# Two-layer transformer encoder with mixed attention heads and gated feed-forward blocks

A Trainium2 kernel in raw Bass, and a series of changes to it. Each change is traced through the code, then its result is given.

The kernel runs two encoder layers on 256 tokens, each with an input projection, two of four kinds of attention head, an output projection, and gate, up and down projections. SyncE streams weights in units into a four-slot ring; ScalarE writes the `w_hi` part, VectorE writes the remainder `w_lo`, and TensorE forms three products per chunk into the PSUM pairs of `ACC`. The input activations are transposed by TensorE into the two banks of `t_bank` and split the same way into `xt_hi` and `xt_lo`, while GpSimd computes the reciprocal norms and keeps the residual in `x_res`. Each engine has its own program, and counted semaphores such as `hi_ready`, `lo_ready`, `unit_used`, `t_hi` and `t_read` order them. ScalarE and VectorE run their attention work `LEAD` = 3 units behind the weight splits.

## The inputs

The reference program's inputs, by name, type and shape:

~~~text
x: float32 [1, 256, 2048]
attn_norm: float32 [2, 2048]
ffn_norm: float32 [2, 2048]
ab_w_in: float32 [1, 2048, 4608]
ab_w_out: float32 [1, 2048, 2048]
a_q_norm: float32 [1, 128]
a_k_norm: float32 [1, 128]
a_rpb: float32 [1, 8, 15, 31]
b_q_norm: float32 [1, 128]
b_k_norm: float32 [1, 128]
cd_w_in: float32 [1, 2048, 5120]
cd_w_out: float32 [1, 2048, 2048]
c_q_norm: float32 [1, 128]
c_k_norm: float32 [1, 128]
c_sink: float32 [1, 12]
d_q_norm: float32 [1, 128]
d_k_norm: float32 [1, 128]
w_gate: float32 [2, 2048, 5632]
w_up: float32 [2, 2048, 5632]
w_down: float32 [2, 5632, 2048]
~~~

## The kernel

This version passes the check below. Parts that the changes do not touch are left out, as marked.

~~~python
from contextlib import ExitStack
import concourse.bass as bass
from concourse import mybir
F32 = mybir.dt.float32
F32R = mybir.dt.float32r
BF16 = mybir.dt.bfloat16
ALU = mybir.AluOpType
ACT = mybir.ActivationFunctionType
AX = mybir.AxisListType
P = 128
SEQ = 256
TOK = SEQ // P
D_MODEL = 2048
FFN = 5632
DH = 128
N = 512
KC = D_MODEL // P
HC = FFN // P
XT = D_MODEL // N
HT = FFN // N
EPS = 1e-6
SCALE = DH ** -0.5
RING = 4
LEAD = RING - 1
UC = 2
KU = KC // UC
DOWN_UNITS = [(k, 2) for k in range(0, 20, 2)] + [(k, 1) for k in range(20, 24)] + [(k, 2) for k in range(24, HC, 2)]
DU = len(DOWN_UNITS)
assert DU % RING == 0 and KU % RING == 0 and sum(n for _, n in DOWN_UNITS) == HC
AB_TILES = [(8, "kv_b", 0), (6, "q_b", 0), (7, "q_b", 4), (0, "q_a", 0), (2, "k_a", 0), (4, "v_a", 0),
            (1, "q_a", 4), (3, "k_a", 4), (5, "v_a", 4)]
CD_TILES = [(8, "k_d", 0), (5, "q_d", 0), (6, "q_d", 4), (7, "q_d", 8), (3, "k_c", 0), (4, "v_c", 0),
            (0, "q_c", 0), (1, "q_c", 4), (2, "q_c", 8), (9, "v_d", 0)]
AB_ITEMS = ([("b", h, 25 + 3 * h, 30 + 3 * h, 32 + 3 * h) for h in range(8)]
            + [("a", h, t, t + 4, t + 6) for h, t in enumerate((50, 53, 56, 59, 72, 73, 74, 75))])
CD_ITEMS = ([("d", s, 43 + 4 * s, 48 + 4 * s, pv) for s, pv in enumerate((82, 83, 84, 87))]
            + [("c", h, t, t + 4, pv) for h, (t, pv) in enumerate(
                ((63, 69), (65, 71), (67, 73), (69, 75), (71, 77), (73, 79), (74, 80), (75, 81),
                 (79, 85), (81, 86), (82, 88), (83, 89)))])
AB_CHUNKS = list(range(8, 16)) + list(range(8))
CD_CHUNKS = list(range(8)) + list(range(12, 16)) + list(range(8, 12))
CHUNK_OF = {"a": 0, "b": 8, "c": 0, "d": 12}
MASK_OF = {"c": 0, "d": 1}
OUT_UNITS = [(n, k) for half in range(2) for n in range(2) for k in range(4 * half, 4 * half + 4)]
OUT_UNITS += [(n, k) for n in range(2, XT) for k in range(KU)]
OUT_END = [max(i for i, (tile, _) in enumerate(OUT_UNITS) if tile == n) for n in range(XT)]
PAIR_UNITS = 2 * KU
class Mixer:
    def __init__(self, layer, tiles, items, chunks, fills, heads_before, qk_before, finished_before, last_users):
# ... lines 50 to 67 left out
        for p in self.qk_tiles:
            if tiles[p][1][0] == "q" or tiles[p][1] == "k_a":
                self.finish_rank[p] = finished_before + len(self.finish_rank)
        self.pv = sorted(range(len(items)), key=lambda n: (items[n][4], n))
        self.pv_rank = {n: r for r, n in enumerate(self.pv)}
        self.banks, self.bank_waits = [], []
# ... lines 74 to 85 left out
    def exp_tick(self, n):
        kind, _, at, *_ = self.items[n]
        return at + (3 if kind == "d" else 2)
    def qk_tick(self, p, after):
        return KU * (p + 1) + after
    def raw_stage(self, p):
        return 3 * (self.qk_rank[p] % 2)
    def block_tick(self, p):
        kind = self.tiles[p][1]
        return self.qk_tick(p, {"q_a": 1, "q_c": 1, "k_c": 3, "k_d": 3}.get(kind, 2))
# ... lines 96 to 122 left out
    def __init__(self, eng, sem):
        self.eng, self.sem, self.n = eng, sem, 0
# ... lines 125 to 128 left out
def encoder(nc, x, attn_gain, ffn_gain, ab_w_in, ab_w_out, a_gain, a_bias, b_gain, cd_w_in, cd_w_out,
            cd_gain, cd_gain_rot, sink, w_gate, w_up, w_down, ident, ident16, masks, axial, partial, out):
    ph, mixers, n_units = plan()
    with ExitStack() as ctx:
        def sb(name, shape, dt=F32, c=ctx):
            return c.enter_context(nc.sbuf_tensor(name, shape, dt))
        def sem(name):
            return ctx.enter_context(nc.semaphore(name))
        psum = ctx.enter_context(nc.psum_tensor("psum", [P, 8, N], F32))
        ACC = [psum[:, 0:2, :], psum[:, 2:4, :]]
        SCORES = 2
        TBANK = 5
        OBANK = 7
# ... lines 142 to 163 left out
        sb("front_pad", [P, 32])
        x_res = sb("x_res", [P, TOK, D_MODEL])
        xt_hi = sb("xt_hi", [P, KC, SEQ], F32R)
        xt_lo = sb("xt_lo", [P, KC, SEQ], F32R)
        w_raw = sb("w_raw", [P, RING, UC, N])
        w_hi = sb("w_hi", [P, RING, UC, N], F32R)
        w_lo = sb("w_lo", [P, RING, UC, N], F32R)
        stage = [sb(f"stage{k}", [P, TOK, N]) for k in range(4)]
        probs = sb("probs", [P, 3, TOK, SEQ])
        turn_sb = sb("turn_sb", [P, 4, SEQ])
# ... lines 174 to 196 left out
            sb("cd_pad1", [P, KC, SEQ], c=cd)
            qt_d = sb("qt_d", [P, 3, TOK, 4, P], c=cd)
            d_pt = sb("d_pt", [P, 4, TOK, SEQ], c=cd)
            cd_pt = sb("cd_pt", [P, 2, TOK, SEQ], c=cd)
            partial_sb = sb("partial_sb", [P, 4, 2, TOK, 32], c=cd)
            cd_gain_sb = sb("cd_gain_sb", [P, 4, DH], c=cd)
        ht_hi = sb("ht_hi", [P, HC, SEQ], F32R)
        ht_lo = sb("ht_lo", [P, HC, SEQ], F32R)
        cd_rot_sb = sb("cd_rot_sb", [P, 4, 2, 32])
        x_loaded = [sem(f"x_loaded{j}") for j in range(XT)]
        ident_loaded = sem("ident_loaded")
        const_loaded = sem("const_loaded")
        const2_loaded = sem("const2_loaded")
        cd_const_loaded = sem("cd_const_loaded")
        bias_loaded = [sem(f"bias_loaded{k}") for k in range(2)]
        w_loaded = [sem(f"w_loaded{s}") for s in range(RING)]
        hi_ready = sem("hi_ready")
        lo_ready = sem("lo_ready")
        unit_used = sem("unit_used")
        acc_done = [sem("acc0_done"), sem("acc1_done")]
        acc_free = [sem("acc0_free"), sem("acc1_free")]
# ... lines 218 to 246 left out
        def t_bank(f):
            return psum[:, TBANK + f % 2, :].rearrange("p (c t) -> p c t", c=2)
        def wait_read(eng, *fills):
            for f in fills:
                eng.wait_ge(t_read[f % 2], f // 2 + 1)
        def o_bank():
            return psum[:, OBANK, 0:SEQ]
        def heads_of(s, n):
            return s[:, :, 0:n * DH].rearrange("p t (h d) -> p t h d", d=DH)
        def keys_tensor(kind):
            return {"kv_b": kt_b, "k_a": kt_a, "k_c": kt_c, "k_d": kt_d}[kind]
        def query_tile(kind, h0):
            return {"q_b": qt_b, "q_a": qt_a, "q_c": qt_c, "q_d": qt_d}[kind][:, h0 // 4]
        def query(kind, h, tok):
            return {"a": qt_a, "b": qt_b, "c": qt_c, "d": qt_d}[kind][:, h // 4, tok, h % 4, :]
        def keys(kind, h):
            kt = {"a": kt_a, "b": kt_b, "c": kt_c, "d": kt_d}[kind]
            return kt[:, h // 4, :, :, h % 4, :].rearrange("p a t i -> p t a i")
        def query_scale(m, kind, h):
            return q_scale[:, m.scale_rank[m.tile_of("q_" + kind, h)], :, h % 4]
        def landed_chunk(c):
            return land_sb[:, :, :, c, :].rearrange("p a t i -> p t a i")
# ... lines 269 to 277 left out
        def residual_units(layer, name, n):
            p = ph[name, layer]
            return p["u"] + (OUT_END[n] + 1 if name == "out" else (n + 1) * DU)
        def wait_residual(eng, layer, name, n):
            pair, use = residual_use(layer, name, n)
            eng.wait_ge(acc_free[pair], use * 2 + 2)
        def moved(name, n):
            return name == "out" and isinstance(n, int) and n < 2
        def turn_count(layer, name, n):
            return n + (ph[name, layer]["th"] - 2 * XT) // 2 + 1 - 2 * (layer + 1)
        def split_count(layer, name, half):
            return ph[name, layer]["th"] - 2 * XT + half + 1
        RES = {("out", 0): 0, ("down", 0): XT, ("out", 1): 2 * XT, ("down", 1): 3 * XT}
        LN_OF = {("out", 0): 1, ("down", 0): 2, ("out", 1): 3}
        GAIN_OF = [0, 2, 1, 3]
# ... lines 293 to 295 left out
        block_dram = nc.dram_tensor("block_dram", (P, 4, TOK * 4 * 32), F32, kind="Internal").ap()
        block = ctx.enter_context(nc.Block())
        @block.sync
        def _(sp):
            def load(u, slot, src, c0, n, cols, first=False):
                if not first:
                    sp.wait_ge(lo_ready, u - RING + 1)
                rows = src[c0 * P:(c0 + n) * P, cols].rearrange("(c p) n -> p c n", p=P)
                sp.dma_start(w_raw[:, slot, 0:n, :], rows).then_inc(w_loaded[slot], 16)
            def load_input(j):
                xv = x.rearrange("(t p) n -> p t n", p=P)
                sp.dma_start(x_res[:, :, j * N:(j + 1) * N], xv[:, :, j * N:(j + 1) * N]).then_inc(x_loaded[j], 16)
            def move_blocks(layer, v):
                m = mixers[layer]
                moves = [(m.block_tick(p) + RING + LEAD + 1, p) for p in m.qk_tiles]
                moves += [(KU * len(m.tiles) + OUT_END[n] + RING + LEAD + 1, None) for n in range(2)]
                for i, (at, p) in enumerate(moves):
                    move = m.move0 + i
                    kind = "residual" if p is None else m.tiles[p][1]
                    run = TOK * 32 * (2 if kind == "kv_b" else 4)
                    if v == at:
                        sp.wait_ge(blocks_ready, move + 1)
                        if move:
                            sp.wait_ge(landed, 64 * move)
                        sp.dma_start(block_dram[:, :, 0:run], turn_sb[:, :, 0:run]
                                     ).then_inc(blocks_out, 16)
                    if v == at + 1:
                        sp.wait_ge(blocks_out, 16 * (move + 1))
                        if kind[0] == "k":
                            dst = keys_tensor(kind)[:, m.tiles[p][2] // 4]
                        else:
                            dst = land_sb[:]
                            done = m.finish_rank[p] if p is not None else m.finished + len(m.finish_rank)
                            if done:
                                sp.wait_ge(qk_ready, done)
                            if i == len(moves) - 1:
                                sp.wait_ge(tile_split, split_count(layer, "out", 1))
                        dst = dst.rearrange("p a t c i -> p a (t c i)")
                        for b in range(4):
                            src = block_dram[:, b, 0:run].rearrange("(a j) x -> j a x", a=4)
                            sp.dma_start(dst[32 * b:32 * b + 32], src).then_inc(landed, 64 // 4)
            constants = [(axial_sb[:], axial, const2_loaded), (b_gain_sb[:], b_gain, const2_loaded),
                         (gain_a[:], a_gain, const2_loaded), (sink_sb[:], sink, const2_loaded),
                         (mask_sb[:], masks, const2_loaded), (ident16_sb[:], ident16, const2_loaded),
                         (gain_x[:, 2:4, :], ffn_gain, const2_loaded), (cd_rot_sb[:], cd_gain_rot, const2_loaded),
                         (bias_sb[:, 0], a_bias[0], bias_loaded[0]), (bias_sb[:, 1], a_bias[1], bias_loaded[1])]
            sp.dma_start(ident_sb[:], ident).then_inc(ident_loaded, 16)
            load_input(0)
            for layer in range(2):
                m = mixers[layer]
                for p, (col, _, _) in enumerate(m.tiles):
                    for k in range(KU):
                        u = ph["in", layer]["u"] + KU * p + k
                        if 1 <= u < XT:
                            load_input(u)
                        move_blocks(layer, KU * p + k)
                        load(u, k % RING, w_in[layer], UC * k, UC, slice(col * N, col * N + N), first=u < RING)
                        if RING <= u < RING + len(constants) // 2:
                            for dst, src, loaded in constants[2 * (u - RING):2 * (u - RING) + 2]:
                                sp.dma_start(dst, src).then_inc(loaded, 16)
                for i, (n, k) in enumerate(OUT_UNITS):
                    move_blocks(layer, KU * len(m.tiles) + i)
                    load(ph["out", layer]["u"] + i, i % RING, w_out[layer], m.chunks[UC * k], UC,
                         slice(n * N, n * N + N))
                with sp.Fori(0, HT) as i:
                    for half, w in enumerate((w_gate[layer], w_up[layer])):
                        for k in range(KU):
                            load(i * (2 * KU) + (ph["up", layer]["u"] + half * KU + k), k % RING, w, UC * k, UC,
                                 bass.ds(i * N, N))
                with sp.Fori(0, XT) as n:
                    for k, (c0, nc_) in enumerate(DOWN_UNITS):
                        load(n * DU + (ph["down", layer]["u"] + k), k % RING, w_down[layer], c0, nc_, bass.ds(n * N, N))
        @block.tensor
        def _(pe):
            def unit(u, slot, hi, lo, chunks, pair, use, first, last):
                pe.wait_ge(lo_ready, u + 1)
                for tok in range(TOK):
                    if first:
                        pe.wait_ge(acc_free[pair], use * TOK + (tok + 1 - TOK)) if use_positive(use, tok) else None
                    ts = slice(tok * P, tok * P + P)
                    for c, chunk in enumerate(chunks):
                        acc = ACC[pair][:, tok, :]
                        nc.tensor.matmul(acc, hi[:, chunk, ts], w_hi[:, slot, c, :], start=first and c == 0, stop=False)
                        nc.tensor.matmul(acc, hi[:, chunk, ts], w_lo[:, slot, c, :], start=False, stop=False)
                        end = last and c == len(chunks) - 1
                        mm = nc.tensor.matmul(acc, lo[:, chunk, ts], w_hi[:, slot, c, :], start=False, stop=end)
                    if last and tok == 0:
                        mm.then_inc(acc_done[pair], 1)
                mm.then_inc(unit_used, 1)
            def use_positive(use, tok):
                return not isinstance(use, int) or use > 0
            def wait_t_free(f):
                if f >= 2:
                    wait_read(pe, f - 2)
            def transposes(src, bank):
                for c in range(2):
                    for tok in range(TOK):
                        mm = nc.tensor.transpose(t_bank(bank)[:, c, tok * P:tok * P + P], src(c, tok), ident_sb[:])
                mm.then_inc(t_full, 1)
            def attention(layer, t):
                m = mixers[layer]
                for n, (kind, h, _, at, _) in enumerate(m.items):
                    if t == at:
                        f = m.fill["p", n]
                        pe.wait_ge(probs_ready, m.head0 + n + 1)
                        pe.wait_ge(t_read[0], XT + f)
                        slot = 0 if kind == "d" else n % 3
                        transposes(lambda kt, qt: probs[:, slot, qt, kt * P:kt * P + P], 0)
                for n in m.pv:
                    kind, h, _, _, at = m.items[n]
                    if t == at:
                        r = m.pv_rank[n]
                        pe.wait_ge(t_read[0], XT + m.fill["p", n] + 1)
                        vt = {"a": v_a, "b": v_b, "c": v_c, "d": v_d}[kind]
                        vh = {"a": h, "b": h // 4, "c": h // 3, "d": h}[kind]
                        vp = {"a": m.tile_of("v_a", h) if kind == "a" else 0, "b": 0,
                              "c": m.v_tiles[0], "d": m.v_tiles[-1]}[kind]
                        pe.wait_ge(acc_free[0], TOK * (ph["in", layer]["a"] + vp + 1))
                        if m.head0 + r:
                            pe.wait_ge(ot_ready, m.head0 + r)
                        for kt in range(TOK):
                            mm = nc.tensor.matmul(o_bank(), vt[:, kt, vh * DH:vh * DH + DH],
                                                  pt_of(layer, n)[:, kt, :], start=kt == 0, stop=kt == TOK - 1)
                        mm.then_inc(o_full, 1)
                for n, (kind, h, at, *_) in enumerate(m.items):
                    if t == at:
                        need = {"a": ("k_a", h), "b": ("q_b", h), "c": ("q_c", h), "d": ("q_d", 8 + h)}[kind]
                        p = m.tile_of(*need)
                        pe.wait_ge(qk_ready, m.finish_rank[p] + 1)
                        if kind in "cd" and n in (0, 4):
                            pe.wait_ge(const2_loaded, CONST2)
                        for what, count in m.bank_waits[n].items():
                            pe.wait_ge({"biased": biased, "exp_done": exp_done}[what], count)
                        for g, b in enumerate(m.banks[n]):
                            qh = 4 * g + h
                            kh = {"a": h, "b": h // 4, "c": h // 3, "d": h}[kind]
                            for tok in range(TOK):
                                dst = psum[:, SCORES + b, tok * SEQ:tok * SEQ + SEQ]
                                if kind in "cd":
                                    nc.tensor.matmul(dst, ident16_sb[:], mask_sb[:, MASK_OF[kind] + g, tok, :],
                                                     start=True, stop=False)
                                mm = nc.tensor.matmul(dst, query(kind, qh, tok), keys(kind, kh),
                                                      start=kind in "ab", stop=True)
                        mm.then_inc(l_full, 1)
            def input_transposes(j):
                pe.wait_ge(x_loaded[j], 16)
                for half in range(2):
                    wait_t_free(2 * j + half)
                    transposes(lambda c, tok: x_res[:, tok, (4 * j + 2 * half + c) * P:(4 * j + 2 * half + c + 1) * P],
                               half)
            pe.wait_ge(ident_loaded, 16)
            input_transposes(0)
            for layer in range(2):
                m, pi, po, pu, pd = mixers[layer], *(ph[s, layer] for s in ("in", "out", "up", "down"))
                for p in range(len(m.tiles)):
                    for k in range(KU):
                        t = KU * p + k
                        if layer == 0 and p == 0 and k % 2 == 0 and k // 2 + 1 < XT:
                            input_transposes(k // 2 + 1)
                        if p == 0:
                            if layer == 0:
                                wait_read(pe, k)
                            else:
                                pe.wait_ge(tile_split, split_count(0, "down", k))
                        unit(pi["u"] + t, k % RING, xt_hi, xt_lo, (2 * k, 2 * k + 1), 0, pi["a"] + p, k == 0, k == KU - 1)
                        attention(layer, t)
                for i, (n, k) in enumerate(OUT_UNITS):
                    chunks = m.chunks[2 * k:2 * k + 2]
                    if n == 0:
                        ready = max(m.pv_rank[j] for j, (kind, h, *_) in enumerate(m.items) if CHUNK_OF[kind] + h in chunks)
                        pe.wait_ge(ot_ready, m.head0 + ready + 1)
                    pair, use = residual_use(layer, "out", n)
                    unit(po["u"] + i, i % RING, ht_hi, ht_lo, chunks, pair, use, k == 0, k == KU - 1)
                    if i < PAIR_UNITS:
                        attention(layer, KU * len(m.tiles) + i)
                def up_tile(i, first):
                    for half in range(2):
                        for k in range(KU):
                            if first and half == 0:
                                pe.wait_ge(tile_split, split_count(layer, "out", k))
                            unit(i * (2 * KU) + (pu["u"] + half * KU + k), k % RING, xt_hi, xt_lo, (2 * k, 2 * k + 1),
                                 half, i + (pu["a"] if half == 0 else pu["b"]), k == 0, k == KU - 1)
                up_tile(0, True)
                with pe.Fori(0, HT - 1) as j:
                    up_tile(j + 1, False)
                def down_tile(n, first):
                    for k, (c0, nch) in enumerate(DOWN_UNITS):
                        if first:
                            pe.wait_ge(tile_split, split_count(layer, "up", (c0 + nch - 1) // 2))
                        unit(n * DU + (pd["u"] + k), k % RING, ht_hi, ht_lo, range(c0, c0 + nch), 0, n + pd["a"],
                             k == 0, k == DU - 1)
                down_tile(0, True)
                with pe.Fori(0, XT - 1) as j:
                    down_tile(j + 1, False)
        @block.scalar
        def _(act):
            def split(u, slot, n=UC, ring_full=True):
                act.wait_ge(w_loaded[slot], loads(u, slot))
                if ring_full:
                    act.wait_ge(unit_used, u - RING + 1)
                nc.scalar.activation(w_hi[:, slot, 0:n, :], w_raw[:, slot, 0:n, :], ACT.Copy).then_inc(hi_ready, 1)
# ... lines 497 to 500 left out
            def tok_done(pair, tok, uses, units):
                if tok == 0:
                    act.wait_ge(acc_done[pair], uses)
                else:
                    act.wait_ge(unit_used, units)
            def fill_to_xt(f_count, bank, chunk, gain, gain_col):
                act.wait_ge(t_full, f_count)
                for c in range(2):
                    ins = nc.scalar.activation(chunk_of(xt_hi, chunk, c), t_bank(bank)[:, c, :], ACT.Copy,
                                               scale=gain_of(gain, gain_col, c))
                ins.then_inc(t_hi, 1)
            def chunk_of(t, chunk, c):
                return t[:, bass.ds(chunk + c, 1), :].rearrange("p c t -> p (c t)")
            def gain_of(gain, col, c):
                return gain_x[:, gain, bass.ds(col + c, 1)]
# ... lines 516 to 522 left out
            def residual_hi(layer, name, n):
                gain = GAIN_OF[LN_OF[name, layer]]
                if moved(name, n):
                    act.wait_ge(landed, 64 * (mixers[layer].move0 + len(mixers[layer].qk_tiles) + n + 1))
                else:
                    act.wait_ge(turned, turn_count(layer, name, n))
                for half in range(2):
                    for c in range(2 * half, 2 * half + 2):
                        if moved(name, n):
                            dst = xt_hi[:, n * 4 + c, :].rearrange("p (t a i) -> p t a i", t=TOK, a=4)
                            src = landed_chunk(c)
                        else:
                            dst, src = chunk_of(xt_hi, n * 4, c), turn_sb[:, c, :]
                        ins = nc.scalar.activation(dst, src, ACT.Copy, scale=gain_of(gain, n * 4, c))
                    ins.then_inc(t_hi, 1)
            def store(n):
                dst = out.rearrange("(t p) n -> p t n", p=P)
                for tok in range(TOK):
                    act.wait_ge(acc_free[0], n * 2 + (2 * ph["down", 1]["a"] + tok + 1))
                    act.dma_start(dst[:, tok, bass.ds(n * N, N)], stage[0][:, tok, :]).then_inc(stored, 16)
            def silu(layer, i):
                pu = ph["up", layer]
# ... lines 545 to 554 left out
            def evacuate(layer, p):
                m, pi = mixers[layer], ph["in", layer]
                _, kind, h0 = m.tiles[p]
                if p == 0:
                    act.wait_ge(rstd_ready, 2 * layer + 1)
                    act.wait_ge(x_stored, RES["out", layer] + 1)
                raw = stage[m.raw_stage(p)] if kind[0] in "qk" else None
                if kind[0] in "qk" and m.qk_rank[p] > 1:
                    act.wait_ge(blocks_ready, m.move0 + m.qk_rank[p] - 1)
                for tok in range(TOK):
                    tok_done(0, tok, pi["a"] + p + 1, pi["u"] + KU * (p + 1))
                    scale = rstd[:, 2 * layer, tok:tok + 1]
                    acc = ACC[0][:, tok, :]
                    if kind == "kv_b":
                        nc.scalar.activation(v_b[:, tok, :], acc[:, 2 * DH:], ACT.Copy, scale=scale)
                        nc.scalar.activation(raw[:, tok, 0:2 * DH], acc[:, 0:2 * DH], ACT.Copy,
                                             scale=scale).then_inc(acc_free[0], 1)
                    elif kind[0] == "v":
                        dst = {"v_a": v_a, "v_c": v_c, "v_d": v_d}[kind][:, tok, h0 * DH:h0 * DH + N]
                        nc.scalar.activation(dst, acc, ACT.Copy, scale=scale).then_inc(acc_free[0], 1)
                    else:
                        nc.scalar.activation(raw[:, tok, :], acc, ACT.Copy, scale=scale).then_inc(acc_free[0], 1)
            def attention(layer, t):
# ... lines 578 to 616 left out
                for n, (kind, h, at, *_) in enumerate(m.items):
                    if t == m.exp_tick(n):
# ... lines 619 to 621 left out
                        for tok in range(TOK):
                            bias, den = negmax[:, s, tok:tok + 1], denom[:, s, tok:tok + 1]
                            if kind == "d":
                                src = psum[:, SCORES:SCORES + 3, tok * SEQ:tok * SEQ + SEQ]
                                ins = nc.scalar.activation(probs[:, :, tok, :], src, ACT.Exp, bias=bias, scale=SCALE,
                                                           accum_out=den)
# ... lines 628 to 630 left out
                            else:
                                src = psum[:, SCORES + banks[0], tok * SEQ:tok * SEQ + SEQ]
                                ins = nc.scalar.activation(probs[:, n % 3, tok, :], src, ACT.Exp, bias=bias,
                                                           scale=query_scale(m, kind, h)[:, tok:tok + 1], accum_out=den)
                        if kind == "c":
                            ins = nc.scalar.activation(sinkexp[:, s, :], negmax[:, s, :], ACT.Exp, bias=sink_sb[:, h:h + 1])
                        ins.then_inc(exp_done, 1)
                        if kind == "a" and h + 2 < 8:
                            act.dma_start(bias_sb[:, h % 2], a_bias[h + 2]).then_inc(bias_loaded[h % 2], 16)
            act.dma_start(gain_x[:, 0:2, :], attn_gain).then_inc(const_loaded, 16)
            act.wait_ge(const_loaded, CONST)
            nc.scalar.activation(table_warm[:], gain_x[:, 0, 0:1], ACT.Exp, scale=0.0)
            def input_hi(j):
                for half in range(2):
                    fill_to_xt(2 * j + half + 1, half, 4 * j + 2 * half, 0, 4 * j + 2 * half)
            def input_ssq(j):
                act.wait_ge(x_loaded[j], 16)
                if j:
                    act.wait_ge(ssq_done, j)
                for tok in range(TOK):
                    ins = nc.scalar.activation(stage[2][:, tok, :], x_res[:, tok, j * N:(j + 1) * N], ACT.Square,
                                               accum_out=ssq[:, tok, j:j + 1])
                ins.then_inc(ssq_done, 1)
            for layer in range(2):
                m, pi, po, pu, pd = mixers[layer], *(ph[s, layer] for s in ("in", "out", "up", "down"))
                for p in range(len(m.tiles)):
                    for k in range(KU):
                        u = pi["u"] + KU * p + k
                        if k == LEAD and p:
                            evacuate(layer, p - 1)
                        if layer == 0 and p == 0 and k % 2 == 0:
                            input_hi(k // 2)
                        split(u, k % RING, ring_full=u >= RING)
                        if layer == 0 and p == 0 and k % 2 == 1:
                            input_ssq(k // 2)
                        attention(layer, KU * p + k - LEAD)
                        if layer == 1 and p == 0 and k == LEAD + 3:
                            residual_hi(0, "down", XT - 1)
                        if layer == 1 and p == 0 and k == LEAD + 2:
                            residual_ssq(0, "down", XT - 1)
                            act.wait_ge(unit_used, pi["u"])
                            act.dma_start(partial_sb[:], partial).then_inc(cd_const_loaded, 16)
                            act.dma_start(cd_gain_sb[:], cd_gain).then_inc(cd_const_loaded, 16)
                for i in range(len(OUT_UNITS)):
# ... lines 675 to 684 left out
                def up_tile(i, first):
                    for half in range(2):
                        for k in range(KU):
# ... lines 688 to 697 left out
                            if not first and half == 0 and k == LEAD + 3:
                                hidden_hi(layer, i - 1)
                up_tile(0, True)
                with act.Fori(0, HT - 1) as j:
                    up_tile(j + 1, False)
                def down_tile(n, first):
                    for k, (_, nch) in enumerate(DOWN_UNITS):
# ... lines 705 to 713 left out
                        elif k == LEAD + 1:
                            store(n - 1)
                down_tile(0, True)
                with act.Fori(0, XT - 1) as j:
                    down_tile(j + 1, False)
            store(XT - 1)
            act.wait_ge(stored, 16 * TOK * (XT + 1))
        @block.vector
        def _(dve):
            step = Steps(dve, dve_step)
            def split(u, slot, n=UC):
                dve.wait_ge(hi_ready, u + 1)
                nc.vector.tensor_tensor(w_lo[:, slot, 0:n, :], w_raw[:, slot, 0:n, :],
                                        w_hi[:, slot, 0:n, :].bitcast(F32), ALU.subtract).then_inc(lo_ready, 1)
            def tok_done(pair, tok, uses, units):
                if tok == 0:
                    dve.wait_ge(acc_done[pair], uses)
                else:
                    dve.wait_ge(unit_used, units)
            def fill_to_xt(hi_count, bank, chunk, gain, gain_col):
                dve.wait_ge(t_hi, hi_count)
                for c in range(2):
                    hi = xt_hi[:, bass.ds(chunk + c, 1), :].rearrange("p c t -> p (c t)")
                    lo = xt_lo[:, bass.ds(chunk + c, 1), :].rearrange("p c t -> p (c t)")
                    ins = nc.vector.scalar_tensor_tensor(out=lo, in0=t_bank(bank)[:, c, :],
                                                         scalar=gain_x[:, gain, bass.ds(gain_col + c, 1)],
                                                         in1=hi.bitcast(F32), op0=ALU.mult, op1=ALU.subtract)
                ins.then_inc(t_read[bank], 1)
            def residual_add(layer, name, n):
                if (name, layer) == ("down", 1):
                    dve.wait_ge(x_stored, RES[name, layer] + 1)
                    dve.wait_ge(stored, n * (16 * TOK) + 16 * TOK)
                else:
                    dve.wait_ge(x_stored, n + (RES[name, layer] + 1))
                    dve.wait_ge(ssq_done, n + XT * LN_OF[name, layer])
                if name == "out" and isinstance(n, int) and 1 <= n <= 2:
                    dve.wait_ge(blocks_ready, mixers[layer].move0 + len(mixers[layer].qk_tiles) + n)
                pair, use = residual_use(layer, name, n)
                for tok in range(TOK):
                    tok_done(pair, tok, use + 1, residual_units(layer, name, n))
                    ins = nc.vector.tensor_tensor(stage[0][:, tok, :], ACC[pair][:, tok, :],
                                                  x_res[:, tok, bass.ds(n * N, N)], ALU.add)
                    ins.then_inc(acc_free[pair], 1)
            def turn(layer, name, n, q):
                if q == 0:
# ... lines 759 to 763 left out
                    if name == "out":
                        dve.wait_ge(blocks_out, 16 * (mixers[layer].move0 + len(mixers[layer].qk_tiles) + 2))
                src = stage[1 if name == "up" else 0][:].rearrange("p t (c r j) -> p r c t j", c=4, r=4)
                dst = turn_sb[:].rearrange("p c (t q i) -> p q c t i", t=TOK, q=4)
                for r in range(4):
# ... lines 769 to 795 left out
            def mean_square(ln):
                dve.wait_ge(ssq_done, XT * (ln + 1))
                nc.vector.tensor_reduce(msq[:], ssq[:], AX.X, ALU.add).then_inc(msq_ready, 1)
# ... lines 799 to 915 left out
            def attention(layer, t):
# ... lines 917 to 930 left out
                for n, (kind, h, at, *_) in enumerate(m.items):
                    s = n % 4
                    if t == at + 1:
# ... lines 934 to 937 left out
                        if kind == "a":
                            dve.wait_ge(bias_loaded[h % 2], 16 * (h // 2 + 1))
                            b = m.banks[n][0]
                            for tok in range(TOK):
                                src = psum[:, SCORES + b, tok * SEQ:tok * SEQ + SEQ]
                                ins = nc.vector.scalar_tensor_tensor(out=logit_sb[:, n % 2, tok], in0=src,
                                                                     scalar=sr[:, tok:tok + 1],
# ... lines 945 to 951 left out
                        if kind == "d":
                            for tok in range(TOK):
                                ins = nc.vector.tensor_reduce(rowmax[:, s, tok:tok + 1],
                                                              psum[:, SCORES:SCORES + 3, tok * SEQ:tok * SEQ + SEQ],
                                                              AX.XY, ALU.max)
                            step.then(ins)
                        else:
                            b = m.banks[n][0]
                            src = psum[:, SCORES + b, :].rearrange("p (t k) -> p t k", t=TOK)
                            step.then(nc.vector.tensor_reduce(rowmax[:, s], src, AX.X, ALU.max))
                        if kind == "d":
# ... lines 963 to 974 left out
                        if kind == "d":
                            step.then(nc.vector.tensor_tensor(probs[:, 0], probs[:, 0], probs[:, 1], ALU.add))
                            step.then(nc.vector.tensor_tensor(probs[:, 0], probs[:, 0], probs[:, 2], ALU.add))
                        step.then(nc.vector.reciprocal(rdenom[:, s], denom[:, s]))
                        slot = 0 if kind == "d" else n % 3
                        for tok in range(TOK):
                            ins = nc.vector.tensor_scalar(probs[:, slot, tok, :], probs[:, slot, tok, :],
                                                          rdenom[:, s, tok:tok + 1], None, ALU.mult)
                        ins.then_inc(probs_ready, 1)
            def input_lo(j):
                for half in range(2):
                    fill_to_xt(2 * j + half + 1, half, 4 * j + 2 * half, 0, 4 * j + 2 * half)
            for layer in range(2):
                m, pi, po, pu, pd = mixers[layer], *(ph[s, layer] for s in ("in", "out", "up", "down"))
                for p in range(len(m.tiles)):
                    for k in range(KU):
                        if layer == 1 and p == 0 and k == LEAD - 1:
                            residual_add(0, "down", XT - 1)
                        if layer == 0 and p == 0 and k % 2 == 0:
                            input_lo(k // 2)
                        split(pi["u"] + KU * p + k, k % RING)
                        if layer == 0 and p == 0 and k == KU - 1:
                            mean_square(0)
                        attention(layer, KU * p + k - LEAD)
                        if layer == 1 and p == 0 and LEAD - 1 <= k < LEAD + 3:
                            turn(0, "down", XT - 1, k - LEAD + 1)
                        if layer == 0 and p == 1 and k == 0:
                            dve.wait_ge(const2_loaded, CONST2)
                            step.then(nc.vector.tensor_scalar(neg_sink[:], sink_sb[:], -1.0, None, ALU.mult))
                            g = b_gain_sb[:].unsqueeze(2).broadcast_to([P, 4, TOK, DH])
                            step.then(nc.vector.tensor_tensor(axial_sb[:], axial_sb[:], g, ALU.mult))
# ... lines 1006 to 1075 left out
        def _(pool):
            step = Steps(pool, pool_step)
            step.then(nc.gpsimd.memset(minus_half[:], -0.5))
            nc.gpsimd.sem_inc(x_stored, 1)
            nc.gpsimd.sem_inc(stored, 16 * TOK)
            def norm_rstd(ln):
                pool.wait_ge(msq_ready, ln + 1)
                step.then(nc.gpsimd.tensor_scalar(msq_eps[:], msq[:], 1.0 / D_MODEL, EPS, ALU.mult, ALU.add))
                nc.gpsimd.tensor_tensor(rstd[:, ln], msq_eps[:], minus_half[:, 0:TOK], ALU.pow).then_inc(rstd_ready, 1)
            def head_rstds(layer):
                m = mixers[layer]
                for q, p in enumerate(m.qk_tiles):
                    nh = 2 if m.tiles[p][1] == "kv_b" else 4
                    for tok in range(TOK):
                        pool.wait_ge(hssq_ready, TOK * (m.qk0 + q) + tok + 1)
                        mean, eps, dst = 1.0 / DH, EPS, head_rstd[:, tok, 0:nh]
                        if p in m.scale_rank:
                            mean, eps, dst = 1.0, DH * EPS, q_scale[:, m.scale_rank[p], tok]
                        step.then(nc.gpsimd.tensor_scalar(head_eps[:, tok, 0:nh], head_ssq[:, tok, 0:nh], mean, eps,
                                                          ALU.mult, ALU.add))
                        nc.gpsimd.tensor_tensor(dst, head_eps[:, tok, 0:nh], minus_half[:, 0:nh],
                                                ALU.pow).then_inc(hrstd_ready, 1)
            def keep_residual(layer, name):
                if name == "out":
                    for n in range(XT):
                        wait_residual(pool, layer, name, n)
                        nc.gpsimd.tensor_copy(x_res[:, :, n * N:n * N + N], stage[0][:]).then_inc(x_stored, 1)
                    return
                with pool.Fori(0, XT) as n:
                    wait_residual(pool, layer, name, n)
                    nc.gpsimd.tensor_copy(x_res[:, :, bass.ds(n * N, N)], stage[0][:]).then_inc(x_stored, 1)
            norm_rstd(0)
            head_rstds(0)
            keep_residual(0, "out")
            norm_rstd(1)
            keep_residual(0, "down")
            norm_rstd(2)
            head_rstds(1)
            keep_residual(1, "out")
            norm_rstd(3)
# ... lines 1116 to 1122 left out
def kernel(**inputs):
# ... lines 1124 to 1130 left out
    def bcast(v):
        return np.ascontiguousarray(np.broadcast_to(v[None], (P,) + v.shape))
    def by_partition(t):
        return np.ascontiguousarray(np.moveaxis(t.reshape(TOK, P, *t.shape[1:]), 0, 1))
# ... lines 1135 to 1176 left out
    for name, v in arrays.items():
        feeds[f"in_{name}"] = np.ascontiguousarray(v)
        args.append(nc.dram_tensor(f"in_{name}", v.shape, mb.dt.from_np(v.dtype), kind="ExternalInput").ap())
    out = nc.dram_tensor("out", (SEQ, D_MODEL), mb.dt.float32, kind="ExternalOutput").ap()
# ... lines 1181 to 1184 left out
~~~

## The check

Each version is built for the chip and then run in the instruction-level simulator with its race detector on. The run must end, and the outputs must be finite and agree with the reference within bounds. A version can fail by a data race (a PSUM bank conflict among them), a semaphore race, a deadlock, NaN or inf, wrong values, a read of memory that it has not written, or a refusal by the build. The simulator fills memory that was never written with NaN and refuses most reads of bytes that still belong to an earlier tile.

## Change 1, to the kernel above

This one passes the check and is taken as given; a later change starts from it.

~~~diff
--- before.py
+++ after.py
@@ -26,6 +26,7 @@
 KU = KC // UC
 DOWN_UNITS = [(k, 2) for k in range(0, 20, 2)] + [(k, 1) for k in range(20, 24)] + [(k, 2) for k in range(24, HC, 2)]
 DU = len(DOWN_UNITS)
+WARM = 10
 assert DU % RING == 0 and KU % RING == 0 and sum(n for _, n in DOWN_UNITS) == HC
 AB_TILES = [(8, "kv_b", 0), (6, "q_b", 0), (7, "q_b", 4), (0, "q_a", 0), (2, "k_a", 0), (4, "v_a", 0),
             (1, "q_a", 4), (3, "k_a", 4), (5, "v_a", 4)]
~~~

## Change 2, on top of change 1

~~~diff
--- before.py
+++ after.py
@@ -204,8 +204,9 @@
         ht_hi = sb("ht_hi", [P, HC, SEQ], F32R)
         ht_lo = sb("ht_lo", [P, HC, SEQ], F32R)
         cd_rot_sb = sb("cd_rot_sb", [P, 4, 2, 32])
-        x_loaded = [sem(f"x_loaded{j}") for j in range(XT)]
+        x_loaded = [sem(f"x_loaded{h}") for h in range(KU)]
         ident_loaded = sem("ident_loaded")
+        warm_ready = sem("warm_ready")
         const_loaded = sem("const_loaded")
         const2_loaded = sem("const2_loaded")
         cd_const_loaded = sem("cd_const_loaded")
@@ -303,9 +304,10 @@
                     sp.wait_ge(lo_ready, u - RING + 1)
                 rows = src[c0 * P:(c0 + n) * P, cols].rearrange("(c p) n -> p c n", p=P)
                 sp.dma_start(w_raw[:, slot, 0:n, :], rows).then_inc(w_loaded[slot], 16)
-            def load_input(j):
+            def load_input(h):
+                cols = slice(h * UC * P, (h + 1) * UC * P)
                 xv = x.rearrange("(t p) n -> p t n", p=P)
-                sp.dma_start(x_res[:, :, j * N:(j + 1) * N], xv[:, :, j * N:(j + 1) * N]).then_inc(x_loaded[j], 16)
+                sp.dma_start(x_res[:, :, cols], xv[:, :, cols]).then_inc(x_loaded[h], 16)
             def move_blocks(layer, v):
                 m = mixers[layer]
                 moves = [(m.block_tick(p) + RING + LEAD + 1, p) for p in m.qk_tiles]
@@ -340,14 +342,13 @@
                          (mask_sb[:], masks, const2_loaded), (ident16_sb[:], ident16, const2_loaded),
                          (gain_x[:, 2:4, :], ffn_gain, const2_loaded), (cd_rot_sb[:], cd_gain_rot, const2_loaded),
                          (bias_sb[:, 0], a_bias[0], bias_loaded[0]), (bias_sb[:, 1], a_bias[1], bias_loaded[1])]
-            sp.dma_start(ident_sb[:], ident).then_inc(ident_loaded, 16)
             load_input(0)
             for layer in range(2):
                 m = mixers[layer]
                 for p, (col, _, _) in enumerate(m.tiles):
                     for k in range(KU):
                         u = ph["in", layer]["u"] + KU * p + k
-                        if 1 <= u < XT:
+                        if 1 <= u < KU:
                             load_input(u)
                         move_blocks(layer, KU * p + k)
                         load(u, k % RING, w_in[layer], UC * k, UC, slice(col * N, col * N + N), first=u < RING)
@@ -438,27 +439,30 @@
                                 mm = nc.tensor.matmul(dst, query(kind, qh, tok), keys(kind, kh),
                                                       start=kind in "ab", stop=True)
                         mm.then_inc(l_full, 1)
-            def input_transposes(j):
-                pe.wait_ge(x_loaded[j], 16)
-                for half in range(2):
-                    wait_t_free(2 * j + half)
-                    transposes(lambda c, tok: x_res[:, tok, (4 * j + 2 * half + c) * P:(4 * j + 2 * half + c + 1) * P],
-                               half)
+            def input_transposes(h):
+                pe.wait_ge(x_loaded[h], 16)
+                wait_t_free(h)
+                transposes(lambda c, tok: x_res[:, tok, (2 * h + c) * P:(2 * h + c + 1) * P], h % 2)
+            pe.wait_ge(warm_ready, 1)
+            blank = stage[3][:, 0, :].bitcast(BF16)
+            for _ in range(WARM):
+                nc.tensor.matmul(psum[:, OBANK, :], blank[:, 0:P], blank[:, 0:N], start=True, stop=True)
             pe.wait_ge(ident_loaded, 16)
             input_transposes(0)
+            input_transposes(1)
             for layer in range(2):
                 m, pi, po, pu, pd = mixers[layer], *(ph[s, layer] for s in ("in", "out", "up", "down"))
                 for p in range(len(m.tiles)):
                     for k in range(KU):
                         t = KU * p + k
-                        if layer == 0 and p == 0 and k % 2 == 0 and k // 2 + 1 < XT:
-                            input_transposes(k // 2 + 1)
                         if p == 0:
                             if layer == 0:
                                 wait_read(pe, k)
                             else:
                                 pe.wait_ge(tile_split, split_count(0, "down", k))
                         unit(pi["u"] + t, k % RING, xt_hi, xt_lo, (2 * k, 2 * k + 1), 0, pi["a"] + p, k == 0, k == KU - 1)
+                        if layer == 0 and p == 0 and k + 2 < KU:
+                            input_transposes(k + 2)
                         attention(layer, t)
                 for i, (n, k) in enumerate(OUT_UNITS):
                     chunks = m.chunks[2 * k:2 * k + 2]
@@ -638,14 +642,15 @@
                         ins.then_inc(exp_done, 1)
                         if kind == "a" and h + 2 < 8:
                             act.dma_start(bias_sb[:, h % 2], a_bias[h + 2]).then_inc(bias_loaded[h % 2], 16)
+            act.dma_start(ident_sb[:], ident).then_inc(ident_loaded, 16)
             act.dma_start(gain_x[:, 0:2, :], attn_gain).then_inc(const_loaded, 16)
             act.wait_ge(const_loaded, CONST)
             nc.scalar.activation(table_warm[:], gain_x[:, 0, 0:1], ACT.Exp, scale=0.0)
-            def input_hi(j):
-                for half in range(2):
-                    fill_to_xt(2 * j + half + 1, half, 4 * j + 2 * half, 0, 4 * j + 2 * half)
+            def input_hi(h):
+                fill_to_xt(h + 1, h % 2, 2 * h, 0, 2 * h)
             def input_ssq(j):
-                act.wait_ge(x_loaded[j], 16)
+                for h in (2 * j, 2 * j + 1):
+                    act.wait_ge(x_loaded[h], 16)
                 if j:
                     act.wait_ge(ssq_done, j)
                 for tok in range(TOK):
@@ -659,11 +664,15 @@
                         u = pi["u"] + KU * p + k
                         if k == LEAD and p:
                             evacuate(layer, p - 1)
-                        if layer == 0 and p == 0 and k % 2 == 0:
-                            input_hi(k // 2)
+                        if u == 0:
+                            input_hi(0)
                         split(u, k % RING, ring_full=u >= RING)
-                        if layer == 0 and p == 0 and k % 2 == 1:
-                            input_ssq(k // 2)
+                        if u == 0:
+                            input_hi(1)
+                        if layer == 0 and p == 0 and k >= 2:
+                            input_hi(k)
+                        if layer == 0 and 7 <= u < 7 + XT:
+                            input_ssq(u - 7)
                         attention(layer, KU * p + k - LEAD)
                         if layer == 1 and p == 0 and k == LEAD + 3:
                             residual_hi(0, "down", XT - 1)
@@ -722,6 +731,7 @@
         @block.vector
         def _(dve):
             step = Steps(dve, dve_step)
+            nc.vector.memset(stage[3][:, 0, :], 0.0).then_inc(warm_ready, 1)
             def split(u, slot, n=UC):
                 dve.wait_ge(hi_ready, u + 1)
                 nc.vector.tensor_tensor(w_lo[:, slot, 0:n, :], w_raw[:, slot, 0:n, :],
~~~

The change loads and transposes the input in eight pieces, issues the `ident` load from ScalarE, delays `input_ssq`, and adds warm-up matmuls on a zeroed `stage[3]`. Two things are to be checked: whether the warm-up reads of `stage[3]` are ordered between the memset and `evacuate`'s first write there, and whether `input_lo` and `mean_square(0)`, left in place, wait only for work that can proceed without later VectorE splits.

`nc.vector.memset(stage[3][:, 0, :], 0.0).then_inc(warm_ready, 1)` raises the count that `pe.wait_ge(warm_ready, 1)` needs before the 10 warm-up matmuls. The `BF16` view has 1024 zeroed columns, of which they read at most 512. `evacuate` writes `raw` after `tok_done`, which first waits on `acc_done[0]`, raised by a unit's matmul issued later than the warm-up. The Trainium skill's page "TensorE: Matmul & The Clock Gate" states that matmuls complete in program order, so those reads are over by then.

`input_lo(j)` runs at `k == 2 * j` and waits for `t_hi` 2j+1 and 2j+2. Fills 0 and 1 are transposed before any unit. For j >= 1 the fills follow units 2j-2 and 2j-1, which need `lo_ready` 2j and fills through 2j-1; VectorE has issued both already. ScalarE's splits ahead of these fills wait for no unit below u = 4, and from there `split(2j+1)` waits for `unit_used` 2j-2, which is less.

`mean_square(0)` stands after `split(7)` and waits for `ssq_done` 4, raised at u = 10. ScalarE's split there needs `unit_used` 7, hence `lo_ready` 7, and VectorE has supplied 8. The first `evacuate` comes at u = 11, behind all of this.

Verdict: it passes the check.

Result: the version passed the check.

## Change 3, on top of change 2

~~~diff
--- before.py
+++ after.py
@@ -26,7 +26,7 @@
 KU = KC // UC
 DOWN_UNITS = [(k, 2) for k in range(0, 20, 2)] + [(k, 1) for k in range(20, 24)] + [(k, 2) for k in range(24, HC, 2)]
 DU = len(DOWN_UNITS)
-WARM = 10
+WARM = 6
 assert DU % RING == 0 and KU % RING == 0 and sum(n for _, n in DOWN_UNITS) == HC
 AB_TILES = [(8, "kv_b", 0), (6, "q_b", 0), (7, "q_b", 4), (0, "q_a", 0), (2, "k_a", 0), (4, "v_a", 0),
             (1, "q_a", 4), (3, "k_a", 4), (5, "v_a", 4)]
~~~

The change lowers `WARM` from 10 to 6, so TensorE issues four fewer warm-up matmuls into `OBANK` before the first transposes. Two things are to be checked: whether every later read of `OBANK` follows a matmul with `start=True` that overwrites the warm-up result, and whether no semaphore count depends on the number of warm-up matmuls.

`for _ in range(WARM):` repeats one matmul: destination `psum[:, OBANK, :]`, operands from the zeroed `blank`, `start=True`. Each overwrites, so six leave the same 512 zero columns in bank 7 as ten. `o_bank()` covers columns 0 to 255 of that bank, and the loop that multiplies by `vt` writes it with `start=kt == 0`, raising `o_full` only after the second matmul. The Trainium skill's page "PSUM — Partial Sum Buffer" states that a first matmul of a group clears the bank's written bits and overwrites, so no warm-up value enters a sum announced by `o_full`. `ACC` holds banks 0 to 3 and `t_bank` banks 5 and 6, so neither meets bank 7.

The warm-up matmul carries no `then_inc`. `warm_ready` rises once, at the memset, and is waited for once, at 1, ahead of the loop. `t_full` rises in `transposes`, and `unit_used` and `acc_done` rise in `unit`, all after the loop. The first transposes still wait for `ident_loaded` 16 and `x_loaded[0]` 16 and still bring `t_full` to 1. No count contains `WARM`.

Verdict: it passes the check.

Result: the version passed the check.

## Change 4, on top of change 2

~~~diff
--- before.py
+++ after.py
@@ -992,19 +992,22 @@
                             ins = nc.vector.tensor_scalar(probs[:, slot, tok, :], probs[:, slot, tok, :],
                                                           rdenom[:, s, tok:tok + 1], None, ALU.mult)
                         ins.then_inc(probs_ready, 1)
-            def input_lo(j):
-                for half in range(2):
-                    fill_to_xt(2 * j + half + 1, half, 4 * j + 2 * half, 0, 4 * j + 2 * half)
+            def input_lo(h):
+                fill_to_xt(h + 1, h % 2, 2 * h, 0, 2 * h)
             for layer in range(2):
                 m, pi, po, pu, pd = mixers[layer], *(ph[s, layer] for s in ("in", "out", "up", "down"))
                 for p in range(len(m.tiles)):
                     for k in range(KU):
                         if layer == 1 and p == 0 and k == LEAD - 1:
                             residual_add(0, "down", XT - 1)
-                        if layer == 0 and p == 0 and k % 2 == 0:
-                            input_lo(k // 2)
+                        if layer == 0 and p == 0 and k == 0:
+                            input_lo(0)
                         split(pi["u"] + KU * p + k, k % RING)
-                        if layer == 0 and p == 0 and k == KU - 1:
+                        if layer == 0 and p == 0 and k == 0:
+                            input_lo(1)
+                        if layer == 0 and p == 0 and k >= 2:
+                            input_lo(k)
+                        if layer == 0 and p == 1 and k == 2:
                             mean_square(0)
                         attention(layer, KU * p + k - LEAD)
                         if layer == 1 and p == 0 and LEAD - 1 <= k < LEAD + 3:
~~~

The change makes VectorE's `input_lo` handle one fill per call, mostly after that unit's `split`, and moves `mean_square(0)` to tile 1, `k == 2`. Two things are to be checked: whether each fill's `t_hi` and `t_read` waits can be met in the order the three engines issue their work, and whether `mean_square(0)` is reachable before ScalarE's `evacuate` needs `rstd_ready`.

In tile 0 VectorE issues `input_lo(0)`, `split(0)`, `input_lo(1)`, `split(1)`, then `split(k)` and `input_lo(k)` for k = 2 to 7. `input_lo(h)` waits for `t_hi` h+1, which `input_hi(h)` raises after `t_full` h+1. Fills 0 and 1 are transposed before any unit. Fill h >= 2 is transposed after unit h-2, which needs `lo_ready` h-1 and the `t_read` of fill h-2; `wait_t_free(h)` asks for that same fill. `split(h-2)` and `input_lo(h-2)` stand earlier on VectorE. From h = 4, ScalarE's `split(h)`, ahead of `input_hi(h)`, needs `unit_used` h-3, so units through h-4. Every wait points at earlier work.

`mean_square(0)` follows `split(10)`, which waits for `hi_ready` 11, and then waits for `ssq_done` 4. At u = 10 ScalarE runs `split(10)` and then `input_ssq(u - 7)` with argument 3, the fourth of its four calls. That split needs `unit_used` 7, so only units 0 to 6 of tile 0. `evacuate(layer, p - 1)` first runs at u = 11, where `k == LEAD`. Both counts exist before it, and GpSimd can raise `rstd_ready` to 1.

Verdict: it passes the check.

Result: the version passed the check.

## Change 5, on top of change 2

~~~diff
--- before.py
+++ after.py
@@ -992,19 +992,22 @@
                             ins = nc.vector.tensor_scalar(probs[:, slot, tok, :], probs[:, slot, tok, :],
                                                           rdenom[:, s, tok:tok + 1], None, ALU.mult)
                         ins.then_inc(probs_ready, 1)
-            def input_lo(j):
-                for half in range(2):
-                    fill_to_xt(2 * j + half + 1, half, 4 * j + 2 * half, 0, 4 * j + 2 * half)
+            def input_lo(h):
+                fill_to_xt(h + 1, h % 2, 2 * h, 0, 2 * h)
             for layer in range(2):
                 m, pi, po, pu, pd = mixers[layer], *(ph[s, layer] for s in ("in", "out", "up", "down"))
                 for p in range(len(m.tiles)):
                     for k in range(KU):
                         if layer == 1 and p == 0 and k == LEAD - 1:
                             residual_add(0, "down", XT - 1)
-                        if layer == 0 and p == 0 and k % 2 == 0:
-                            input_lo(k // 2)
+                        if layer == 0 and p == 0 and k == 0:
+                            input_lo(0)
                         split(pi["u"] + KU * p + k, k % RING)
-                        if layer == 0 and p == 0 and k == KU - 1:
+                        if layer == 0 and p == 0 and k == 0:
+                            input_lo(1)
+                        if layer == 0 and p == 0 and k >= 2:
+                            input_lo(k)
+                        if layer == 0 and p == 1 and k == 3:
                             mean_square(0)
                         attention(layer, KU * p + k - LEAD)
                         if layer == 1 and p == 0 and LEAD - 1 <= k < LEAD + 3:
~~~

The change makes VectorE's `input_lo` handle one fill per call, mostly after that unit's `split`, and moves `mean_square(0)` to tile 1, `k == 3`. Two things are to be checked: whether VectorE's `split` ahead of `mean_square(0)` gets its `hi_ready` count without ScalarE first passing `evacuate`'s `rstd_ready` wait, and whether each `t_hi` and `t_read` wait matches the new fill order.

At tile 1, `k == 3`, VectorE calls `split` with u = 11 before `mean_square(0)`, and `dve.wait_ge(hi_ready, u + 1)` asks for 12. ScalarE raises `hi_ready` once per `split`. Its own step at u = 11 begins with `if k == LEAD and p:`, and `LEAD` is 3, so `evacuate(layer, p - 1)` runs ahead of that split, with `hi_ready` at 11. For tile 0, `evacuate` starts with `act.wait_ge(rstd_ready, 2 * layer + 1)`, a count of 1. GpSimd raises it in `norm_rstd(0)`, after `pool.wait_ge(msq_ready, ln + 1)`, also 1. `mean_square(0)` raises `msq_ready`, and it stands behind `split(11)`.

The circle is closed: VectorE needs `hi_ready` 12 from ScalarE, ScalarE needs `rstd_ready` 1 from GpSimd, and GpSimd needs `msq_ready` 1 from VectorE. `ssq_done` has already reached 4 at u = 10, which does not help. TensorE stops too, since tile 1's first unit waits for the `acc_free[0]` that `evacuate` raises.

The fills are consistent: `input_lo(h)` waits for `t_hi` h+1 and raises `t_read[h % 2]`, and all eight finish in tile 0.

Verdict: it deadlocks.

Result: the version deadlocked.

~~~text
DeadlockException: Deadlock detected!
simulate(): machine quiescent with 64 timeline(s) still parked — deadlock:
  core 0 I-11821: parked on SemWait { wait: SyncWait { sync_type: semaphore, id: 134, ant_name: Some("msq_ready"), wait_mode: sem_ge_imm, wait_value: Some(1), wait_reg: None }, receive_overhead_ns: 35 }
  core 0 I-11823: parked on DeviceAcquire { device: Engine { engine: Pool, component: WAIT_STAGE }, role: OTHER, parts: DeviceParts { mask: 65535, mode: 0 } }
  core 0 I-11825: parked on DeviceAcquire { device: Engine { engine: Pool, component: WAIT_STAGE }, role: OTHER, parts: DeviceParts { mask: 65535, mode: 0 } }
  core 0 I-11827: parked on DeviceAcquire { device: Engine { engine: Pool, component: WAIT_STAGE }, role: OTHER, parts: DeviceParts { mask: 65535, mode: 0 } }
[cut]
~~~

## Change 6, on top of change 2

~~~diff
--- before.py
+++ after.py
@@ -26,7 +26,7 @@
 KU = KC // UC
 DOWN_UNITS = [(k, 2) for k in range(0, 20, 2)] + [(k, 1) for k in range(20, 24)] + [(k, 2) for k in range(24, HC, 2)]
 DU = len(DOWN_UNITS)
-WARM = 10
+WARM = 6
 assert DU % RING == 0 and KU % RING == 0 and sum(n for _, n in DOWN_UNITS) == HC
 AB_TILES = [(8, "kv_b", 0), (6, "q_b", 0), (7, "q_b", 4), (0, "q_a", 0), (2, "k_a", 0), (4, "v_a", 0),
             (1, "q_a", 4), (3, "k_a", 4), (5, "v_a", 4)]
@@ -992,19 +992,22 @@
                             ins = nc.vector.tensor_scalar(probs[:, slot, tok, :], probs[:, slot, tok, :],
                                                           rdenom[:, s, tok:tok + 1], None, ALU.mult)
                         ins.then_inc(probs_ready, 1)
-            def input_lo(j):
-                for half in range(2):
-                    fill_to_xt(2 * j + half + 1, half, 4 * j + 2 * half, 0, 4 * j + 2 * half)
+            def input_lo(h):
+                fill_to_xt(h + 1, h % 2, 2 * h, 0, 2 * h)
             for layer in range(2):
                 m, pi, po, pu, pd = mixers[layer], *(ph[s, layer] for s in ("in", "out", "up", "down"))
                 for p in range(len(m.tiles)):
                     for k in range(KU):
                         if layer == 1 and p == 0 and k == LEAD - 1:
                             residual_add(0, "down", XT - 1)
-                        if layer == 0 and p == 0 and k % 2 == 0:
-                            input_lo(k // 2)
+                        if layer == 0 and p == 0 and k == 0:
+                            input_lo(0)
                         split(pi["u"] + KU * p + k, k % RING)
-                        if layer == 0 and p == 0 and k == KU - 1:
+                        if layer == 0 and p == 0 and k == 0:
+                            input_lo(1)
+                        if layer == 0 and p == 0 and k >= 2:
+                            input_lo(k)
+                        if layer == 0 and p == 1 and k == 2:
                             mean_square(0)
                         attention(layer, KU * p + k - LEAD)
                         if layer == 1 and p == 0 and LEAD - 1 <= k < LEAD + 3:
~~~

The change lowers `WARM` to 6, gives VectorE's `input_lo` one fill per call, mostly after that unit's `split`, and moves `mean_square(0)` to tile 1, `k == 2`. Two things are to be checked: whether `mean_square(0)` and its `ssq_done` wait complete without depending on `evacuate`'s `rstd_ready` wait, and whether `t_read` still orders TensorE's reuse of each `t_bank` after `input_lo`.

`input_ssq(u - 7)` runs on ScalarE at u = 7, 8, 9 and 10, so `ssq_done` reaches 4 at u = 10, after `split(10)` there has raised `hi_ready` to 11. VectorE's `split(10)` needs exactly 11, and `mean_square(0)` behind it needs exactly 4. ScalarE's `split(10)` waits for `unit_used` 7, units 0 to 6, whose `lo_ready` counts end at 7 and, like their `t_read` counts, come from VectorE's work in tile 0. The wait on `rstd_ready` sits in `evacuate`, first called at u = 11, where `k == LEAD`. Neither count needs it, so `msq_ready` becomes 1 and GpSimd can answer.

`input_transposes(h)` writes bank `h % 2` after `wait_t_free(h)`, which for h >= 2 asks `t_read[h % 2]` for (h-2)//2+1. `input_lo(h-2)` makes that increment on the last of its two operations, after waiting for `t_hi` h-1, so ScalarE's copy of the bank is covered too. Fills 0, 2, 4 and 6 bring `t_read[0]` to 4, the `XT` in TensorE's later waits.

The warm-up matmuls carry no `then_inc`, so issuing six moves no count.

Verdict: it passes the check.

Result: the version passed the check.
